# A change to a kernel

A Trainium2 kernel in raw Bass. Each change is traced through the code before it is run; then its result is given, and at the end why.

## The inputs

From the reference program:

~~~python
D_MODEL = 1024
BATCH = 1
SEQ = 1024
DEPTH = 1
CHUNK = 64
EPS = 1e-6
D_MIX = D_MODEL
CONV_K = 4
SSD_HEADS = 8
SSD_HEAD_DIM = 64
SSD_DIM = SSD_HEADS * SSD_HEAD_DIM
SSD_GROUPS = 2
SSD_STATE = 128
SSD_CONV_DIM = SSD_DIM + 2 * SSD_GROUPS * SSD_STATE
ATT_HEADS = 4
ATT_KV_HEADS = 2
ATT_HEAD_DIM = 64
ATT_DIM = ATT_HEADS * ATT_HEAD_DIM
ATT_KV_DIM = ATT_KV_HEADS * ATT_HEAD_DIM
WINDOW = 128
WIN_CHUNKS = WINDOW // CHUNK
GDN_HEADS = 4
GDN_HEAD_K = 64
GDN_HEAD_V = 64
GDN_KDIM = GDN_HEADS * GDN_HEAD_K
GDN_DIM = GDN_HEADS * GDN_HEAD_V
GDN_CONV_DIM = 2 * GDN_KDIM + GDN_DIM
FF = ((8 * D_MODEL // 3 + 255) // 256) * 256
IN_SIZES = (ATT_DIM, ATT_KV_DIM, ATT_KV_DIM,
            SSD_DIM, SSD_CONV_DIM, SSD_HEADS,
            GDN_CONV_DIM, GDN_DIM, GDN_HEADS, GDN_HEADS)
IN_COLS = sum(IN_SIZES)
GRID_W = 64
HEAD_DIM = 64
N_Q_HEADS = 8
N_KV_HEADS = 2
GQA_GROUP = N_Q_HEADS // N_KV_HEADS
ATTN_WIDTH = N_Q_HEADS * HEAD_DIM
Q_BLOCK = 128
CHUNK_2 = 128
def setup_inputs(seed=0):
    out = dict(first_inputs(seed))
    for name, value in second_inputs(seed + 1).items():
        if name != "x":
            out[name + "_2"] = value
    return out
def setup_inputs(seed=0):
    import zlib
    import numpy as np
    out = dict(_drawn_inputs(seed))
    spreads = {}
    factors = {'attn_sinks': 64.0,
     'ssd_conv_b': 5.304,
     'gdn_dt_bias': 33.688,
     'gdn_norm_w': 3.557,
     'norm_gain_2': 3.81,
     'q_gain_2': 8.0,
     'k_gain_2': 8.0,
     'ln_v_gain_2': 8.0,
     'ln_v_bias_2': 33.575,
     'b_spatial_2': 8.0,
     'b_merge_2': 8.0,
     'gdn_A_log': 8.0}
    for name, (base, spread) in spreads.items():
        noise = np.random.default_rng([zlib.crc32(name.encode()), seed]).standard_normal(out[name].shape)
        drawn = base * np.exp(spread * noise) if base else spread * noise
        out[name] = __import__('jax').numpy.asarray(drawn.astype(out[name].dtype))
    for name, factor in factors.items():
        out[name] = (out[name] * factor).astype(out[name].dtype)
    return out
~~~

## The kernel

This version passes the check below. Parts that the changes do not touch are left out, as marked.

~~~python
from contextlib import ExitStack
from itertools import islice
import numpy as np
import concourse.bass as bass
from concourse import mybir
F32 = mybir.dt.float32
F32R = mybir.dt.float32r
BF16 = mybir.dt.bfloat16
I32 = mybir.dt.int32
ALU = mybir.AluOpType
ACT = mybir.ActivationFunctionType
AX = mybir.AxisListType.X
P = 128
T = 1024
NT = T // P
# ... lines 16 to 25 left out
def consts_of_shapes():
    i = np.arange(P)
    ident = np.eye(P)
# ... lines 29 to 49 left out
def weight_units():
# ... lines 51 to 53 left out
        for s, kind in enumerate(kinds):
# ... lines 55 to 84 left out
    for _, _, _, _, parts, _ in DOWN:
        for p in PAIRS:
            ws.append(("ffn_w_down", None, p, parts))
# ... lines 88 to 93 left out
    for kind, j in [("v2", 0), ("ga", 0)] + [("vi", j) for j in range(4)] + [("ga", 1), ("u2", 0), ("u2", 1)]:
        second(kind, j)
    for kind, j in MERGED:
# ... lines 97 to 141 left out
def schedule(units):
    by = {u["kind"]: n for n, u in enumerate(units)}
# ... lines 144 to 147 left out
    def run(kinds, after=lambda kd: []):
        for kd in kinds:
            if kd not in begun:
                s.append(("unit", by[kd]))
            s.extend(sorted((x for d, x in late if d <= 0), key=lambda x: x[0] == "q2B"))
            late[:] = [(d - 1, x) for d, x in late if d > 0] + list(after(kd))
    def flush():
        s.extend([it for _, it in sorted(late, key=lambda x: x[0])])
        late.clear()
    s.append(("cols", 0))
# ... lines 158 to 178 left out
    def at(kind, c, lv=None):
# ... lines 180 to 206 left out
    begin([("q2", 4), ("q2", 0)],
          [],
          [("rows", (1, 1)), ("resid", (1, 1)), ("nsq", (2, 1)), ("norm", (2, 1)), ("load", 2)])
    run([("q2", j) for j in (4, 0, 1, 2, 3)], lambda kd: [(0, ("q2T", kd[1])), (1, ("q2B", kd[1]))])
# ... lines 211 to 229 stand in the diff
        run([("vi", j)], lambda kd: [(0, ("viT", kd[1]))])
    run([("ga", 1)])
    s.append(("ln", 0))
    run([("u2", 0), ("u2", 1)])
# ... lines 234 to 241 left out
    s.append(("sig", 0))
# ... lines 243 to 249 left out
    s.append(("splity", 7))
    s.append(("load", 4))
# ... lines 252 to 255 left out
def products_of(item):
    kind, a = item
    made = {"sa": ["bc0", "bc1"], "rk": ["kT", "qT"], "rj": ["kq0", "kq1"]}
    if kind in made:
# ... lines 260 to 266 left out
    return list(range({"cols": 1, "norm": 8, "mx": 8, "smT": 1, "acs": 1, "convT": 2, "zT": 2, "avT": 2, "q2T": 2, "q2B": 4, "v2T": 2, "viT": 2, "ln": 2, "a2x": 1, "a2v": 0 if kind != "a2v" or a[1] else 1, "a2o": 1,
                       "a2t": 1, "sp": 1, "c3": 1, "ly": 1, "uw": 1, "pa": 1, "sg": 1, "yo": 1, "yd": 1, "st": 1, "r1": 1, "r2": 1,
                       "ap": 2, "ao": 1}.get(kind, 0)))
def build_program(nc, a, out):
    ws, units = weight_units()
    unit_of = {u["kind"]: n for n, u in enumerate(units)}
    sched = schedule(units)
    made = [[x[1]] if x[0] == "unit" else [x[1][0]] if x[0] == "half" else [unit_of[x[1][0], x[1][1:3]]] if x[0] == "tk"
            else [x[1][0], x[1][0] + 1] for x in sched
# ... lines 276 to 285 stand in the diff
        if kind == "unit" or kind == "half" and j[1] == 0 or kind == "a2s":
            at_bank += at_bank % 2
            key, width = ("s", j) if kind == "a2s" else j if kind == "unit" else j[0], 2
        elif kind == "mul":
# ... lines 290 to 316 left out
        before = sorted({bank_last[b] for b in range(b0, b0 + width) if b in bank_last})
# ... lines 318 to 324 left out
    for x, it in enumerate(sched):
        kind, j = it
        if kind in ("unit", "half"):
# ... lines 328 to 338 left out
    for it in sched:
        kind, j = it
        if kind in ("unit", "half", "tk"):
# ... lines 342 to 344 left out
            if units[last_user[w]]["kind"] in EXTRA:
                job_of[w] = len(jobs)
                jobs.append(dict(key=w, slot=EXTRA[units[last_user[w]]["kind"]], user=last_user[w], freed=[]))
# ... lines 348 to 363 left out
        jobs.append(dict(key=key, slot=s0, user=user, freed=[jobs[x]["user"] for x in freed]))
# ... lines 365 to 368 left out
    for n, job in enumerate(jobs):
# ... lines 370 to 377 left out
    for it in sched:
        if it[0] == "tk" and it[1][2] < 3 and it == sched[place[unit_of[it[1][0], it[1][1:3]]]]:
            tok_count[unit_of[it[1][0], it[1][1:3]]] = len(tok_count) + 1
    quarter_jobs = [n for n, job in enumerate(jobs) if isinstance(job["key"], tuple)]
    hi_count_of = {n: x + 1 for x, n in enumerate(quarter_jobs)}
    def low_by(n):
        key = jobs[n]["key"]
        return "dve" if isinstance(key, tuple) and key[0] == "dm" and key[1] in (1, 2, 3, 5, 6) else "pool"
    def weight_op(n):
        key = jobs[n]["key"]
        return DOWN[key[1]][3] if key[0] == "dm" else (ADD, ADD, None, None, ADD, SUB, SUB)[MUL[key[1]]]
    def sum_maker(n):
        key = jobs[n]["key"]
# ... lines 391 to 394 left out
    for x, n in enumerate(y for y in quarter_jobs if weight_op(y) is not None):
        key, who = jobs[n]["key"], sum_maker(n)
# ... lines 397 to 401 left out
    for n in (ND * i + x for i in range(7) if DOWN[i][2] is not None for x in range(ND)):
        i, x = divmod(n, ND)
        sums_at.setdefault(ND * 4 + x if i == 5 else ND // 2 + 1 + x if i == 6 and x < 5 else n - 5, []).append(n)
# ... lines 405 to 409 left out
    for n, job in enumerate(jobs):
        at = max([at] + [place[k] for k in job["freed"]])
        if at < 0:
            first_jobs.append(n)
        else:
            jobs_at.setdefault(sched[at], []).append(n)
    stage_uses = {}
    for it in sched:
# ... lines 418 to 423 left out
    z_dram = nc.dram_tensor("z_spill", [T, 768], F32).ap()
    x1_dram = nc.dram_tensor("x1_spill", [T, D], F32).ap()
    x2_dram = nc.dram_tensor("x2_spill", [T, D], F32).ap()
    a_blocks = nc.dram_tensor("a_blocks", [NT, 4, 4, 32, 32], F32).ap()
    f_dram = nc.dram_tensor("f_spill", [16, P, 512], F32).ap()
    sig_dram = nc.dram_tensor("sig_spill", [STORED, P, 2 * T], F32).ap()
# ... lines 430 to 432 left out
    with ctx:
        def sem(name):
            return ctx.enter_context(nc.semaphore(name))
        def sbuf(name, shape, kb, dt=F32):
            return nc.alloc_sbuf_tensor_at(name, [P] + list(shape), dt, offset=SBUF_BASE + int(kb * 1024), align_bytes=8)
        hT = [sbuf("h_hi", [KD, T], 0, F32R), sbuf("h_lo", [KD, T], 32, F32R)]
# ... lines 439 to 444 left out
        ident = con[:, C_ID:C_ID + P]
# ... lines 446 to 455 left out
        sinkb = sbuf("sinkb", [4], 106.6875)
        ss = sbuf("ss", [NT], 106.75)
        rs = sbuf("rs", [NT], 106.8125)
        nv = sbuf("nv", [64], 106.875)
# ... lines 460 to 467 stand in the diff
        xin = sbuf("xin", [NT, D], 108)
        nsq = sbuf("nsq", [D], 176)
        BC = sbuf("BC", [4, T], 108)
        xs = sbuf("xs", [NT, 512], 124)
        Bt = sbuf("Bt", [NT, 256], 140)
        qkv = sbuf("qkv", [NT, 768], 148)
        aqT = sbuf("aqT", [2, T], 172)
        akT = sbuf("akT", [2, P + T], 180)
# ... lines 476 to 482 left out
        cin = sbuf("cin", [3 + T], 196)
        cacc = [sbuf(f"cacc{i}", [T], 200.5 + 4 * i) for i in range(2)]
# ... lines 485 to 531 left out
        f_at = {(p, m, t): sbuf(f"f{p}_{m}{t}", [512], f_home(p, m, t)[0]) for p in range(1, NF // 2) for m in range(2) for t in range(2)}
        f0 = sbuf("f0", [2, T], 156)
        f_at.update({(0, m, t): f0[:, m, 512 * t:512 * t + 512] for m in range(2) for t in range(2)})
        ring = [[sbuf(f"ring{i}_{k}", [512], (116, 120, 97, 101)[i] + 2 * k, F32R) for k in range(2)] for i in range(4)]
        sum_slots = [sbuf(f"fsum_early{n}", [512], 32 * (n % 2) + 4 * (n // 2)) for n in range(len(early_sums))]
        fsum = [sbuf(f"fsum{i}", [512], 212 + 2 * i) for i in range(2)]
        cmb = [[sbuf(f"cmb{q}_{i}", [4, 512], 108 + 16 * (1, 0, 2).index(q) + 8 * i, F32R) for i in range(2)] for q in range(3)]
        acc = sbuf("acc", [NT, D], 124)
        x1s = [sbuf("x1_first", [4, D], 188), sbuf("x1_second", [4, D], 172)]
        hfull = sbuf("hfull", [KD, T], 172)
        sg = [sbuf(f"sg{i}", [T], 204 + 4 * i) for i in range(2)]
        m1, m4, m3, ca = (sbuf(x, [512], 97 + 2 * i) for i, x in enumerate(("m1", "m4", "m3", "ca")))
# ... lines 544 to 551 left out
        aoT = sbuf("aoT", [4, T], 108)
        qp = sbuf("qp", [8, T], 124, F32R)
        kp = sbuf("kp", [2, 2, T], 156, F32R)
        vp = sbuf("vp", [NT, 2, P], 172, F32R)
        st2 = [sbuf(f"st2_{i}", [T], 180 + 4 * i) for i in range(2)]
        st2q = [sbuf(f"st2q_{i}", [T], 108 + 4 * i) for i in range(2)]
        tok = sbuf("tok", [NT, P], 188)
        sqs = sbuf("sqs", [NT, P], 180)
        rp1 = sbuf("rp1", [NT, P], 192)
        rope = sbuf("rope", [2, NT, P], 196)
        rp2 = sbuf("rp2", [NT, P], 204)
# ... lines 563 to 572 stand in the diff
        identr = sbuf("identr", [P], 105, F32R)
        vist = [sbuf(f"vist{i}", [T], 188 + 4 * i) for i in range(2)]
        wt = [sbuf("wt0", [512], 210), sbuf("wt1", [512], 220)]
        vv = sbuf("vv", [NT, 512], 172)
        vm = vv[:].rearrange("p c (i n) -> p c i n", i=4)
        uT = sbuf("uT", [4, T], 188)
        gaT0 = sbuf("gaT0", [T], 218.75)
        gaT1 = sbuf("gaT1", [T], 212)
# ... lines 581 to 585 left out
        quads = [sbuf(f"quad{i}", [2, T], (204, 172, 180, 212)[i]) for i in range(4)]
        quad_of = {kd: (n - 1) % 3 for n, kd in enumerate(MERGED) if n > 0}
        atT = [sbuf("at_hi", [4, T], 124, F32R), sbuf("at_lo", [4, T], 108, F32R)]
        gmT = [sbuf("gm_hi", [4, T], 140, F32R), sbuf("gm_lo", [4, T], 188, F32R)]
        yt = [sbuf(f"yt{i}", [T], 156 + 4 * i) for i in range(4)]
# ... lines 591 to 594 left out
        G = [ctx.enter_context(nc.psum_tensor(f"gemm{i}", [P, T], F32)) for i in range(2)]
# ... lines 596 to 606 left out
        N = {k: sem(k) for k in (
            "init_done", "masks_ready", "md_ready", "ss_ready", "diag_ready", "diag_scaled", "row_rs", "hi_ready", "conv_acc", "conv_act", "sm_abs", "sm_exp", "inv_done", "x_exp",
# ... lines 609 to 611 left out
            "ga_gated", "pt_used", "fold_ready", "tok_sq", "kx_ready", "ed_ready", "o_summed", "sq_ssd",
# ... lines 613 to 631 left out
        def unit_done(eng, n):
            kd = units[n]["kind"] if not isinstance(n, tuple) else (None,)
            if isinstance(n, tuple) and n[0] == "dm":
                _, i, x = n
# ... lines 636 to 645 left out
        def token_bank(name, h, c):
            return gemm_bank((name, h, c)) if c < 4 else S[prod[("tk", (name, h, 0, 1)), c - 4] % 4][:]
# ... lines 648 to 692 left out
        def scores_consumed(eng, h):
            gemm_consumed(eng, ("s", h))
# ... lines 695 to 733 left out
        def comb_low(eng, q, k):
            eng.wait_ge(N["comb_hi"], 4 * (1, 0, 2, 3, 4).index(q) + k + 1)
            _, _, _, x, dst = comb_of(q, k)
# ... lines 737 to 787 left out
        def side_product(eng, key):
            p = prod[key]
            eng.wait_ge(side_done[p % 4], p // 4 + 1)
            return S[p % 4]
        def side_consumed(eng, key):
            p = prod[key]
            eng.wait_ge(side_read[p % 4], p // 4 + 1)
        class Steps:
# ... lines 796 to 802 left out
            def frees(self, ins, key):
                p = prod[key]
                ins.then_inc(side_read[p % 4], 1)
                self.eng.wait_ge(side_read[p % 4], p // 4 + 1)
# ... lines 807 to 814 left out
            def frees_scores(self, ins, h):
                self.frees_gemm(ins, ("s", h))
        block = ctx.enter_context(nc.Block())
        def hslice(c):
            return slice(c * P, (c + 1) * P)
        def widen(ap, n):
            return ap.unsqueeze(2).to_broadcast([P, ap.shape[1], n])
        def h64(x):
            return x.rearrange("p (h d) -> p h d", d=64)
# ... lines 824 to 867 left out
        def _(sp):
# ... lines 869 to 924 left out
            for w in range(2, len(ws)):
# ... lines 926 to 948 left out
                if w in (down0 + 5, down0 + 12):
                    part = int(w == down0 + 12)
# ... lines 951 to 953 left out
                    for key, n in sorted(spilled.items(), key=lambda x: x[1]):
                        if n // 8 == part:
                            sp.dma_start(f_at[key][:], f_dram[n]).then_inc(f_in[part], 16)
# ... lines 957 to 959 left out
        def _(pool):
# ... lines 961 to 999 left out
            for it in sched:
# ... lines 1001 to 1006 left out
                if kind == "tk" and j[0] == "wo2" and j[2] == 3:
                    name, h, x, hf = j
                    part = slice(512 * h, 512 * h + 512)
# ... lines 1010 to 1084 left out
        def _(pe):
            mm, tr = nc.tensor.matmul, nc.tensor.transpose
# ... lines 1087 to 1091 left out
            def done(last, key):
                last.then_inc(side_done[prod[key] % 4], 1)
# ... lines 1094 to 1201 left out
            for it in sched:
# ... lines 1203 to 1329 left out
                elif kind in ("rk", "rj"):
                    c, z = j, j % 2
                    for key in products_of(it):
                        b = bank((it, key))
                        if key == "kT":
# ... lines 1335 to 1337 left out
                            for p in range(2):
                                tr(b[:, hslice(p)], qkv[:, c, 256 + p * P:256 + (p + 1) * P], ident)
                            for p in range(2):
                                last = tr(b[:, hslice(2 + p)], kb[z][:, hslice(p)], ident)
                        elif key == "qT":
                            for p in range(2):
                                last = tr(b[:, hslice(p)], qkv[:, c, hslice(p)], ident)
# ... lines 1345 to 1418 left out
                elif kind == "q2B":
                    pe.wait_ge(N["rope_done"], (j + 1) % 5 + 1)
                    for n in range(4):
                        b = bank((it, n))
                        for i in range(4):
                            last = tr(b[:, hslice(i)], rpd[:, 4 * (n % 2) + i, n // 2].rearrange("p a d -> p (a d)"), ident)
# ... lines 1425 to 1429 left out
                elif kind == "c3":
                    b = bank((it, 0))
                    (r1, t1), (r2, t2), _ = pair_of(3 + j // 4, j % 4)
# ... lines 1433 to 1436 left out
                elif kind == "a2s":
# ... lines 1438 to 1442 left out
                    banks_free(pe, ("s", j))
                    for s in range(2):
                        t = slice(s * 512, s * 512 + 512)
                        for part in range(2):
# ... lines 1447 to 1473 stand in the diff
                elif kind == "a2o":
                    side_consumed(pe, (("a2v", (j, 0)), 0))
# ... lines 1476 to 1486 stand in the diff
                    done(last, (it, 0))
                elif kind == "sp":
                    if j == 0:
                        pe.wait_ge(N["ln_done"], 1)
# ... lines 1491 to 1498 left out
        def _(act):
            step = Steps(act, act_step)
            af = nc.scalar.activation
            def tokens_copied(it, hf):
# ... lines 1503 to 1505 left out
                step.frees(af(tok_dest(it, hf), b[:].rearrange("p (c n) -> p c n", c=4), ACT.Copy), (it, hf))
# ... lines 1507 to 1510 left out
            def scaled_diag(stage, hf):
                act.wait_ge(N["row_rs"], 2 * stage + hf + 1)
                for c in range(4 * hf + 2, 4 * hf + 4):
                    step(af(diag[:, c, :], ident, ACT.Identity, scale=rs[:, c:c + 1]), "diag_scaled" if c % 2 else None)
            def squares(row, scratch, tiles, ready=lambda c: None):
                for c in tiles:
                    ready(c)
                    ins = af(scratch, row(c), ACT.Square, accum_out=ss[:, c:c + 1])
                    step(ins, "ss_ready" if c == tiles[-1] else None)
            def unit(n):
# ... lines 1521 to 1523 left out
                if kind == "conv":
# ... lines 1525 to 1530 left out
                    step(af(cin[:, 3:3 + T], g[:], ACT.Copy))
                    step.frees_gemm(af(buf[:], g[:], ACT.Identity, bias=cols[:, bcol:bcol + 1], scale=cols[:, wcol:wcol + 1]), n)
                    act.wait_ge(N["conv_acc"], j + 1)
                    step(af(BC[:, j - 4, :] if 4 <= j < 8 else buf[:], buf[:], ACT.Silu), "conv_act")
                elif kind == "sm":
# ... lines 1536 to 1538 left out
                    step.frees_gemm(af(buf[0:16, :], g[0:16, :], ACT.Copy), n)
                elif kind in ("z", "av", "q2", "v2", "vi"):
# ... lines 1541 to 1543 left out
                    f = {"z": ACT.Silu, "vi": ACT.Gelu_apprx_tanh}.get(kind, ACT.Copy)
                    step.frees_gemm(af(buf[:], g[:], f), n)
                elif kind == "aq":
                    gemm_product(act, n)
                    step.frees_gemm(af(aqT[:, j, :], g[:], ACT.Copy), n)
                elif kind == "ak":
                    gemm_product(act, n)
                    step(af(akT[0:64, 0, P:], g[0:64, :], ACT.Copy))
                    step.frees_gemm(af(akT[64:P, 1, P:], g[64:P, :], ACT.Copy), n)
# ... lines 1553 to 1559 left out
            def hi_of_quarter(n):
# ... lines 1561 to 1570 left out
                step(af(quarter(whi, slot), x, ACT.Copy), "w_quarter_hi")
            mul_before = [None]
            def block_hi(n):
# ... lines 1574 to 1581 left out
                x, y, _ = down_blocks(n)
# ... lines 1583 to 1593 left out
                step(af(ring[n % 4][0][:], x, ACT.Copy), "d_hi")
            def mul(j):
                n, i = j
                kind, before = units[n]["kind"][0], mul_before[0]
                def final(i):
                    m, t = mul_part((n, i))
                    count = 4 * pairs_before(n) + (2, 4, 5, 6).index(i) + 1
                    if units[n]["kind"] in MERGED:
# ... lines 1602 to 1604 left out
                        if kind in ("sga", "sgb"):
                            c = 88 + 8 * (kind == "sgb") + j + m
                            step(af(x, x, ACT.Sigmoid, bias=cols[:, c:c + 1]), "quad_ready")
# ... lines 1608 to 1620 left out
                if i in (0, 1, 3):
# ... lines 1622 to 1629 left out
                    if i == 0:
                        step.frees_gemm(af(dst, gemm_bank(j), ACT.Copy), j)
# ... lines 1632 to 1644 left out
            for it in sched:
# ... lines 1646 to 1656 left out
                elif kind == "comb":
# ... lines 1658 to 1661 left out
                    for k in range(4):
# ... lines 1663 to 1666 left out
                        _, _, _, x, dst = comb_of(j, k)
# ... lines 1668 to 1707 left out
                elif kind == "norm":
# ... lines 1709 to 1711 left out
                    for k in range(KD):
# ... lines 1713 to 1715 left out
                        step(af(hT[0][:, k, t], b[:], ACT.Identity, scale=cols[:, g0:g0 + 1]), "hi_ready")
                elif kind == "nk":
                    gemm_product(act, it)
                    step(af(hT[0][:, j, 0:512], gemm_bank(it), ACT.Identity, scale=cols[:, 80 + j:81 + j]), "hi_ready")
                elif kind == "mx":
                    for k in range(KD):
# ... lines 1722 to 1724 left out
                        step(af(dst, b[:], ACT.Copy) if gain is None else af(dst, b[:], ACT.Identity, scale=gain), "hi_ready")
                elif kind == "smT":
                    act.wait_ge(small_loaded, 16 * 7)
                    step(af(easm[:], alog[:], ACT.Exp))
                    act.wait_ge(N["sm_abs"], 1)
                    step(af(sm[2][:], sm[1][:], ACT.Exp, scale=-1.0), "sm_exp")
                elif kind == "acs":
                    act.wait_ge(N["sm_arg"], 1)
                    step(af(beta[:], sm[3][:, :, 8:12], ACT.Exp))
                    side_consumed(act, (it, 0))
                    step(af(eacs[:], nacs[:], ACT.Exp, scale=-1.0))
                    step(af(cd[:], cd[:], ACT.Exp), "eacs_ready")
# ... lines 1737 to 1749 left out
                elif kind == "as":
                    act.wait_ge(N["att_max"], j + 1)
                    g = gemm_bank(it)
                    for i in range(4):
                        ins = af(asb[:, i, :], g[:, 256 * i:256 * i + 256], ACT.Exp, bias=anm[:, i:i + 1], scale=0.125, accum_out=asum[:, i:i + 1])
# ... lines 1755 to 1758 left out
                    step(af(ads[:], ads[:], ACT.Exp), "att_exp")
                elif kind == "ap":
# ... lines 1761 to 1763 left out
                    step.frees(af(apT[:, 0:2], b[:].rearrange("p (i s n) -> p i s n", i=2, s=2), ACT.Copy), (it, 0))
                    b = side_product(act, (it, 1))
                    step.frees(af(apT[:, 2:4], b[:].rearrange("p (i s n) -> p i s n", i=2, s=2), ACT.Copy), (it, 1))
                elif kind == "pa":
# ... lines 1768 to 1771 left out
                    step.frees(af(Eg[z][:], four(b), ACT.Exp), (it, 0))
                    step(af(ed[:, c, 8:12], Eg[z][:, :, P - 1], ACT.Copy), "ed_ready")
                elif kind == "sa":
# ... lines 1775 to 1777 left out
                    for i in range(2):
                        b = side_product(act, (it, f"bc{i}"))
                        for h in range(4):
                            ins = af(E[z][:, 4 * i + h, :], b[:, hslice(h)], ACT.Exp, bias=nacs[:, c, 4 * i + h:4 * i + h + 1])
                            if h < 3:
                                step(ins)
                            else:
                                step.frees(ins, (it, f"bc{i}"))
                    step(af(ed[:, c, 0:8], E[z][:, :, P - 1], ACT.Copy), "ed_ready")
                elif kind == "st":
                    c, z = j, j % 2
                    act.wait_ge(N["gated"], c + 1)
                    for g in range(2):
                        t = slice(256 * g, 256 * g + 256)
                        step(af(mixs[z][:, t], xs[:, c, t], ACT.Square, accum_out=nss_s[:, c, g:g + 1]), "sq_ssd" if g else None)
                elif kind == "sn":
                    act.wait_ge(N["ssd_rs"], j + 1)
                    for c in range(4 * j, 4 * j + 4):
                        for g in range(2):
                            x = xs[:, c, 256 * g:256 * g + 256]
                            step(af(x, x, ACT.Identity, scale=nrs_s[:, c, g:g + 1]), "mix_ssd" if g else None)
                elif kind == "r2":
                    act.wait_ge(N["o_summed"], j + 1)
                    for h in range(4):
                        step(af(gsq[:], qkv[:, j, 64 * h:64 * h + 64], ACT.Square, accum_out=nss_g[:, j, h:h + 1]), "sq_gdn" if h == 3 else None)
                elif kind == "gx":
# ... lines 1804 to 1809 left out
                    for i, d in enumerate((X, XT)):
                        x = qkv[:, c, P * i:P * i + P].rearrange("p (h n) -> p h n", h=4)
                        for b in range(4):
                            n = slice(32 * b, 32 * b + 32)
                            m = con[:, C_B32 + 32 * b:C_B32 + 32 * b + 1]
                            step(af(d[z][:, :, n], x, ACT.Identity, scale=m), "x_exp" if i and b == 3 else None)
                elif kind == "rk":
# ... lines 1817 to 1822 left out
                    step(af(kv[0:64, :, 0, :], v[0:64, 0:2, :], ACT.Copy))
                    step(af(kv[64:P, :, 1, :], v[64:P, 0:2, :], ACT.Copy))
                    step.frees(af(kk[z][:], v[:, 2:4, :], ACT.Copy), (it, "kT"))
                elif kind == "uw":
                    b = side_product(act, (it, 0))
                    step.frees(af(uw[j % 2][:], b[:], ACT.Copy), (it, 0))
                elif kind == "load":
# ... lines 1830 to 1849 left out
                    elif j in (1, 2):
# ... lines 1851 to 1856 left out
                        act.wait_ge(x2_out[0], 16)
                        act.dma_start(rope[:].rearrange("p a c n -> p (a c n)"), a["con2"]).then_inc(rope_loaded, 16)
                        for i, name in enumerate(("q_gain_2", "k_gain_2")):
                            src = a[name]
# ... lines 1861 to 1867 stand in the diff
                            act.dma_start(bsp[64 * h:64 * h + 64], bass.AP(src.tensor, src.offset + h * P, [[0, 64], [2 * P, 4], [1, P]])).then_inc(ln_loaded, 16)
                        for i, name in enumerate(("ln_v_gain_2", "ln_v_bias_2")):
                            src = a[name]
                            act.dma_start(lnp[:, i, :], bass.AP(src.tensor, src.offset, [[0, P], [1, 512]])).then_inc(ln_loaded, 16)
# ... lines 1872 to 1878 left out
                elif kind == "q2B":
# ... lines 1880 to 1882 left out
                    for n in range(4):
# ... lines 1884 to 1886 left out
                        step(af(dst, b[:], ACT.Copy), "hi_ready")
                elif kind == "v2T":
                    for h in range(2):
                        b = side_product(act, (it, h))
                        dst = vp[:, 4 * h:4 * h + 4].rearrange("p c k (s d) -> p c k s d", s=2)[:, :, :, 0, :]
                        step(af(dst, b[:].rearrange("p (c k d) -> p c k d", c=4, k=2), ACT.Copy), "hi_ready")
                elif kind == "ln":
                    b = side_product(act, (it, 0))
                    step.frees(af(wsT[:, 0:4], b[:].rearrange("p (i n) -> p i n", i=4), ACT.Copy), (it, 0))
                    act.wait_ge(N["mean_done"], 1)
                    for c in range(NT):
# ... lines 1898 to 1922 stand in the diff
                        act.wait_ge(N["ga_gated"], 6)
                    else:
                        gemm_product(act, (last_merged, 1))
                        act.wait_ge(N["gb_used"], 8)
                    for k in range(4):
                        step(af((gmT if j else atT)[0][:, k, :], (uT if j else aoT)[:, k, :], ACT.Copy), "split_hi")
                elif kind == "splity":
# ... lines 1930 to 1932 left out
                    step(af(hT[0][:, j, :], yt[j % 4][:], ACT.Copy), "yT_hi")
                elif kind == "c2":
                    if j == 0:
                        side_consumed(act, (("a2t", NT - 1), 0))
                    act.wait_ge(N["c2_s"], j + 1)
                    step(af(cmb2[j // 4][0][:, j % 4, :], csum[j % 2][:], ACT.Copy), "c2_hi")
                elif kind == "c3":
                    (r1, t1), _, _ = pair_of(3 + j // 4, j % 4)
                    b = side_product(act, (it, 0))
                    step(af(hT[1][:, r1, t1], b[:], ACT.Copy), "hi_ready")
# ... lines 1943 to 1953 left out
                elif kind == "final":
                    act.wait_ge(N["rs_ready"], j + 1)
                    for c in range(4 * j, 4 * j + 4):
                        if c % 2 == 0:
                            act.wait_ge(N["ob_gained"], 8 + c + 1)
                            step(af(x2[:, c, :], x2[:, c, :], ACT.Identity, scale=rs[:, c:c + 1]))
# ... lines 1960 to 1965 left out
        def _(dve):
# ... lines 1967 to 1973 left out
            def rsqrt(dst, src, scale, name=None):
                x, t = nv[:, 0:src.shape[1]], nt_[:, 0:src.shape[1]]
                step(v.tensor_scalar(x, src, scale, EPS, ALU.mult, ALU.add))
# ... lines 1977 to 1983 left out
            def low(dst, b, hi, key=None, gain=None):
                hi_count[0] += 1
                dve.wait_ge(N["hi_ready"], hi_count[0])
                if gain is None:
                    ins = v.tensor_tensor(dst, b, hi, ALU.subtract)
                else:
                    ins = v.scalar_tensor_tensor(out=dst, in0=b, scalar=gain, in1=hi, op0=ALU.mult, op1=ALU.subtract)
                step.frees(ins, key)
# ... lines 1992 to 2004 left out
            def unit(n):
# ... lines 2006 to 2008 left out
                if kind == "conv":
                    m, buf = stage_of(kd)
                    gemm_consumed(dve, n)
                    for i in range(3):
                        wcol = i * 8 + j if j < 8 else 32 + i * 6 + j - 8
                        step(v.scalar_tensor_tensor(out=buf[:], in0=cin[:, i:i + T], scalar=cols[:, wcol:wcol + 1], in1=buf[:],
# ... lines 2015 to 2065 left out
            def mul(j):
# ... lines 2067 to 2069 left out
                def add(dst, x, op, last):
                    ins = v.tensor_tensor(dst, x, b, op)
# ... lines 2072 to 2138 left out
            def block_low(n):
# ... lines 2140 to 2142 left out
                x, y, _ = down_blocks(n)
# ... lines 2144 to 2146 left out
            def down_evict(i, c):
# ... lines 2148 to 2156 left out
                for t, h, op in adds:
                    x = acc[:, 4 * t + c, 512 * h:512 * h + 512]
                    ins = v.tensor_tensor(x, x, b, op)
# ... lines 2160 to 2175 left out
            for it in sched:
# ... lines 2177 to 2203 left out
                elif kind == "csum" and j in (0, 1, 3):
                    for k in range(4):
                        comb_source(dve, j, k)
                        x, y, op, dst, _ = comb_of(j, k)
                        step(v.tensor_tensor(dst, x, y, op), "comb_sum")
                elif kind == "csum":
                    for k in range(4):
                        comb_source(dve, j, k)
                        x, y, op, dst, _ = comb_of(j, k)
# ... lines 2213 to 2223 left out
                elif kind == "tk":
                    name, h, x, hf = j
                    part = slice(512 * h, 512 * h + 512)
                    for c in range(4 * hf, 4 * hf + 4) if x == 3 else ():
# ... lines 2228 to 2232 left out
                        else:
                            if (h, c) == (0, 0):
                                dve.wait_ge(x2_in, 32)
                            ins = v.tensor_tensor(ob[:, c, part], b, x2[:, c, part], ALU.add)
# ... lines 2237 to 2247 left out
                elif kind == "norm":
                    stage, hf = j
                    t = slice(hf * 512, hf * 512 + 512)
                    for k in range(KD):
                        b = side_product(dve, (it, k))
                        g0 = 64 + 8 * stage + k
                        if stage == 1:
                            hi_count[0] += 1
                            dve.wait_ge(N["hi_ready"], hi_count[0])
# ... lines 2257 to 2261 left out
                elif kind == "nk":
                    hi_count[0] += 1
                    dve.wait_ge(N["hi_ready"], hi_count[0])
# ... lines 2265 to 2366 left out
                elif kind == "ao":
                    b = side_product(dve, (it, 0))
                    for p in range(2):
                        o = atts[:, j, :].rearrange("p (k q d) -> p q k d", k=2, q=2)[:, p]
                        s = b[:, 0:256].rearrange("p (k q d) -> p q k d", k=2, q=2)[:, p]
                        ins = v.tensor_tensor(o, s, widen(aden[:, 2 * p:2 * p + 2], 64), ALU.mult)
                        if p == 0:
                            step(ins)
                        else:
                            step.frees(ins, (it, 0))
# ... lines 2377 to 2384 left out
                elif kind == "rk":
                    b = side_product(dve, (it, "qT"))
                    step.frees(v.tensor_copy(qT[:, j], b[:, 0:256].rearrange("p (a n) -> p a n", a=2)), (it, "qT"))
                elif kind == "rj":
                    c, z = j, j % 2
                    dve.wait_ge(N["ed_ready"], c + 1)
                    for p in range(2):
                        b = side_product(dve, (it, f"kq{p}"))
                        e = Eg[z][:, 2 * p:2 * p + 2, :].unsqueeze(2).to_broadcast([P, 2, 2, P])
                        step.frees(v.tensor_tensor(SQ[c][:, 2 * p:2 * p + 2], b[:].rearrange("p (h a n) -> p h a n", h=2, a=2), e, ALU.mult), (it, f"kq{p}"))
                elif kind == "sg":
# ... lines 2396 to 2399 left out
                    step.frees(v.tensor_tensor(E[z][:, 4:8, :], E[z][:, 4:8, :], over(b[:, P:2 * P], 4), ALU.mult), (it, 0))
# ... lines 2401 to 2425 left out
                elif kind == "ly":
                    c, lv = j
                    b = side_product(dve, (it, 0))
                    step.frees(v.tensor_tensor(Y[c % 3][:], four(b), over(con[:, C_LV + (lv - 5) * P:C_LV + (lv - 4) * P], 4), ALU.mult), (it, 0))
                elif kind == "lx":
# ... lines 2431 to 2433 left out
                    if lv == 5:
                        b = side_product(dve, (it, "x"))
                        step.frees(v.tensor_tensor(X[z][:], X[z][:], four(b), ALU.subtract), (it, "x"))
                    b = side_product(dve, (it, "t"))
                    step.frees(v.tensor_tensor(XT[z][:], XT[z][:], four(b), ALU.subtract), (it, "t"))
                elif kind == "r1":
# ... lines 2440 to 2443 left out
                    step.frees(v.tensor_tensor(h64(o1[:]), h64(b[:, 256:512]), widen(eacs[:, c, 8:12], 64), ALU.mult), (it, 0))
                elif kind == "r2":
# ... lines 2446 to 2448 left out
                    step.frees(v.tensor_tensor(tS[:], b[:, 256:512].rearrange("p (a n) -> p a n", a=2), over(blk, 2), ALU.mult), (it, 0))
# ... lines 2450 to 2452 left out
                elif kind == "yo":
# ... lines 2454 to 2459 left out
                    step.frees(v.tensor_tensor(h64(mixs[z][:]), h64(b[:]), widen(eacs[:, c, 0:8], 64), ALU.mult), (it, 0))
                    step(v.tensor_tensor(h64(Sst[:]), h64(Sst[:]), widen(cd[:, c, 0:8], 64), ALU.mult))
                elif kind == "yd":
                    b = side_product(dve, (it, 0))
                    m = mixs[j % 2][:]
                    step.frees(v.tensor_tensor(m, m, b[:], ALU.add), (it, 0))
                elif kind == "st":
                    b = side_product(dve, (it, 0))
                    step.frees(v.tensor_tensor(Sst[:], Sst[:], b[:], ALU.add), (it, 0))
# ... lines 2469 to 2485 left out
                elif kind == "v2T":
                    for h in range(2):
                        b = side_product(dve, (it, h))
                        d = vp[:, 4 * h:4 * h + 4].rearrange("p c k (s d) -> p c k s d", s=2)
                        low(d[:, :, :, 1, :], b[:].rearrange("p (c k d) -> p c k d", c=4, k=2), d[:, :, :, 0, :], (it, h))
                    for h in range(2):
                        r = slice(64 * h, 64 * h + 64)
                        for k in range(2):
                            step(v.tensor_copy(fold[r, 64 * k:64 * k + 64], ident[r, r]), "fold_ready" if h and k else None)
                elif kind == "ln":
                    b = side_product(dve, (it, 1))
                    step.frees(v.tensor_copy(wsT[:, 4:8], b[:].rearrange("p (i n) -> p i n", i=4)), (it, 1))
# ... lines 2498 to 2508 left out
                                                    op0=ALU.mult, op1=ALU.add), "ln_done" if c == NT - 1 else None)
                    gemm_consumed(dve, unit_of["ga", 1])
                    step(v.tensor_tensor(aoT[:, 1, :], aoT[:, 1, :], gaT1[:], ALU.mult), "ga_gated")
                elif kind == "a2s":
# ... lines 2513 to 2529 stand in the diff
                elif kind == "load" and j == 3:
                    gemm_consumed(dve, unit_of["ga", 0])
                    step(v.tensor_tensor(aoT[:, 0, :], aoT[:, 0, :], gaT0[:], ALU.mult), "ga_gated")
                    step(v.tensor_copy(identr[:], ident), "idr_ready")
# ... lines 2534 to 2542 left out
                elif kind == "c3":
                    (r1, t1), _, _ = pair_of(3 + j // 4, j % 4)
                    b = side_product(dve, (it, 0))
                    low(hT[0][:, r1, t1], b[:], hT[1][:, r1, t1], (it, 0))
                elif kind == "sp":
                    b = side_product(dve, (it, 0))
                    step.frees(v.tensor_tensor(vm[:, j], b[:].rearrange("p (i n) -> p i n", i=4), bsp[:], ALU.add), (it, 0))
# ... lines 2550 to 2564 left out
def kernel(**inputs):
# ... lines 2566 to 2577 left out
    out = nc.dram_tensor("out", (1, T, D), F32, kind="ExternalOutput").ap()
# ... lines 2579 to 2581 left out
~~~

## The check

Each version is built for the chip and then run in the instruction-level simulator with its race detector on. The run must end, and the outputs must be finite and agree with the reference within bounds. A version can fail by a data race, a semaphore race, a deadlock, NaN or inf, wrong values, a read of memory that it has not written, or a refusal by the build. The simulator fills memory that was never written with NaN and refuses most reads of bytes that still belong to an earlier tile.

## Change 1, to the kernel above

~~~diff
--- before.py
+++ after.py
@@ -211,19 +211,31 @@
     run([("v2", 0)], lambda kd: [(0, ("v2T", 0))])
     run([("ga", 0)])
     flush()
-    pairs = NT * 4
+    groups = 2 * NT
     def scores(n):
-        return [("a2s", n)] if n < 2 * pairs else []
+        return [("a2s", n)] if n < 4 * groups else []
     def exps(n):
-        return [("a2e", n)] if n < 2 * pairs else []
-    s += [("a2s", 0), ("a2s", 1), ("a2e", 0), ("a2s", 2), ("a2e", 1), ("a2s", 3), ("a2x", (0, 0)), ("a2e", 2),
-          ("a2x", (0, 1)), ("a2s", 4), ("a2e", 3)]
-    for m in range(pairs):
-        nxt = m + 1 < pairs
-        s += [("a2x", (m, 2))] + [("a2v", (m, 0)), ("a2x", (m, 3))] + exps(2 * m + 4) + [("a2v", (m, 1))] + scores(2 * m + 5)
-        s += [("a2x", (m + 1, 0))] * nxt + [("a2v", (m, 2))] + [("a2x", (m + 1, 1))] * nxt
-        s += [("a2v", (m, 3))] + exps(2 * m + 5) + scores(2 * m + 6)
-        s += [("a2t", m // 4 - 1)] * (m % 4 == 0 and m > 0) + [("a2o", m)]
+        return [("a2e", n)] if n < 4 * groups else []
+    def turned(n):
+        return [("a2x", (n // 8, n % 8))] if n < 8 * groups else []
+    s += scores(0) + scores(1)
+    for n in range(4):
+        s += exps(n) + scores(n + 2)
+    s += turned(0) + turned(1)
+    for g in range(groups):
+        ahead = 4 * g + 4
+        for k in range(8):
+            if k % 2 == 0 and k < 6:
+                s += exps(ahead + k // 2)
+            elif k == 5:
+                s += exps(ahead + 3)
+            x, v = turned(8 * g + k + 2), [("a2v", (g, k))]
+            s += v + x if k == 6 else x + v
+            if k % 2:
+                s += scores(ahead + (k + 3) // 2)
+            if k == 1 and g > 0:
+                s += [("a2t", (g - 1) // 2 - 1)] * (g % 2 and g > 1) + [("a2o", g - 1)]
+    s += [("a2t", NT - 2), ("a2o", groups - 1)]
     s += [("a2t", NT - 1), ("load", 3)]
     for j in range(4):
         s += [("c2", n) for n in range(3 * j, 3 * j + 3)]
@@ -276,10 +288,17 @@
             if x[0] == "unit" or x[0] in ("half", "tk") and x[1][-1] or x[0] == "mul" and x[1][1] == 0]
     assert sorted(sum(made, [])) == list(range(len(units)))
     prod, n = {}, 0
+    side_uses, turn = [0] * 4, 0
     for it in sched:
         for key in products_of(it):
-            prod[it, key] = n
-            n += 1
+            if it[0] == "a2v":
+                b = 3
+            elif it[0] in ("a2x", "a2o", "a2t"):
+                b, turn = turn % 3, turn + 1
+            else:
+                b, n = n % 4, n + 1
+            prod[it, key] = b + 4 * side_uses[b]
+            side_uses[b] += 1
     gemm_use, bank_last, bank_count, at_bank = {}, {}, [0] * 4, 0
     for it in sched:
         kind, j = it
@@ -460,8 +479,8 @@
         nt_ = sbuf("nt_", [64], 107.125)
         mean = sbuf("mean", [NT], 107.375)
         a2m = sbuf("a2m", [4], 107.4375)
-        a2d = sbuf("a2d", [8], 107.5)
-        a2r = sbuf("a2r", [2], 107.625)
+        a2d = sbuf("a2d", [12], 107.5)
+        a2r = sbuf("a2r", [4], 107.625)
         rs_res = sbuf("rs_res", [NT], 107.65625)
         rr = sbuf("rr", [64], 107.75)
         diag = sbuf("diag", [NT, P], 218.75)
@@ -563,10 +582,10 @@
         rpd = sbuf("rpd", [NT, 2, 2, 64], 208)
         fold = sbuf("fold", [P], 216)
         qkg = sbuf("qkg", [2, 64], 216.5)
-        Pb = [sbuf(f"Pb{i}", [T], 180 + 4 * i) for i in range(4)]
-        PT = [[sbuf(f"PT{i}_{k}", [512], 196 + 4 * i + 2 * k, F32R) for k in range(2)] for i in range(4)]
+        Pb = [sbuf(f"Pb{i}", [T], x) for i, x in enumerate((180, 184, 188, 192, 208, 97, 101))]
+        PT = [[sbuf(f"PT{i}_{k}", [512], 196 + 4 * i + 2 * k, F32R) for k in range(2)] for i in range(3)]
         ot = sbuf("ot", [512], 212)
-        ovt = [sbuf(f"ovt{i}", [256], 214 + i) for i in range(2)]
+        ovt = sbuf("ovt", [512], 214)
         cmb2 = [[sbuf(f"cmbs{q}_{i}", [4, 512], 124 + 16 * q + 8 * i, F32R) for i in range(2)] for q in range(3)]
         hF = [x[:].bitcast(F32) for x in hT]
         csum = [m1, ca]
@@ -1447,27 +1466,25 @@
                             last = mm(gemm_bank(("s", j))[:, t], qp[:, h, hslice(c)], kp[:, h // 4, part, t], start=part == 0, stop=part == 1)
                     last.then_inc(gemm_done[gemm_use["s", j][1]], 1)
                 elif kind == "a2x":
-                    m, q = j
+                    g, q = j
                     if q == 0:
-                        scores_consumed(pe, 2 * m)
-                        scores_consumed(pe, 2 * m + 1)
+                        for n in range(4):
+                            scores_consumed(pe, 4 * g + n)
                     b = bank((it, 0))
                     for i in range(4):
-                        last = tr(b[:, hslice(i)], Pb[(2 * m + i % 2) % 4][:, hslice(2 * q + i // 2)], ident)
+                        last = tr(b[:, hslice(i)], Pb[(4 * g + i) % 7][:, hslice(q)], ident)
                     done(last, (it, 0))
                 elif kind == "a2v":
-                    m, q = j
+                    g, q = j
                     if j == (0, 0):
                         for s in range(2):
                             side_consumed(pe, (("v2T", 0), s))
-                    key = ("a2v", (m, 0)), 0
+                    key = ("a2v", (g, 0)), 0
                     b = bank(key) if q == 0 else S[prod[key] % 4]
                     side_consumed(pe, (("a2x", j), 0))
-                    for i in range(2):
-                        for part in range(2):
-                            last = mm(b[:, 0:256], vp[:, 2 * q + i, m % 4 // 2, :], PT[q][part][:, 256 * i:256 * i + 256],
-                                      start=q == 0 and i == 0 and part == 0, stop=q == 3 and i == 1 and part == 1)
-                    if q < 3:
+                    for part in range(2):
+                        last = mm(b[:], vp[:, q, g % 2, :], PT[(8 * g + q) % 3][part][:], start=q == 0 and part == 0, stop=q == 7 and part == 1)
+                    if q < 7:
                         last.then_inc(N["pt_used"], 1)
                     else:
                         done(last, key)
@@ -1476,11 +1493,11 @@
                     if j == 0:
                         pe.wait_ge(N["fold_ready"], 1)
                     b = bank((it, 0))
-                    for i in range(2):
-                        last = mm(b[:, hslice(i)], ovt[j % 2][:, hslice(i)], fold[:], start=True, stop=True)
+                    for i in range(4):
+                        last = mm(b[:, 64 * i:64 * i + 64], ovt[:, hslice(i)], fold[:, 0:64], start=True, stop=True)
                     done(last, (it, 0))
                 elif kind == "a2t":
-                    side_consumed(pe, (("a2o", 4 * j + 3), 0))
+                    side_consumed(pe, (("a2o", 2 * j + 1), 0))
                     b = bank((it, 0))
                     for i in range(4):
                         last = tr(b[:, hslice(i)], ot[:, hslice(i)], ident)
@@ -1861,7 +1878,7 @@
                             act.dma_start(qkg[:, i, :], bass.AP(src.tensor, src.offset, [[0, P], [1, 64]])).then_inc(rope_loaded, 16)
                     elif j == 3:
                         side_consumed(act, (("a2t", NT - 1), 0))
-                        side_product(act, (("a2v", (NT * 4 - 1, 0)), 0))
+                        side_product(act, (("a2v", (2 * NT - 1, 0)), 0))
                         act.dma_start(wsr[:], a["w_spatial_2"].rearrange("g i j -> i g j")).then_inc(ln_loaded, 16)
                         src = a["b_spatial_2"]
                         for h in range(2):
@@ -1898,25 +1915,27 @@
                         step(af(lsq[:], vv[:, c, :], ACT.Square, bias=mean[:, c:c + 1], accum_out=ss[:, c:c + 1]), "ln_sq")
                 elif kind == "a2e":
                     act.wait_ge(N["a2_max"], j + 1)
-                    if j >= 4:
-                        side_product(act, (("a2x", (j // 2 - 2, 3)), 0))
+                    if j >= 7:
+                        side_product(act, (("a2x", ((j - 7) // 4, 7)), 0))
                     g = scores_product(act, j)
-                    step.frees_scores(af(Pb[j % 4][:], g[:], ACT.Exp, bias=a2m[:, j % 4:j % 4 + 1], scale=-1.0,
-                                         accum_out=a2d[:, j % 8:j % 8 + 1]), j)
+                    step.frees_scores(af(Pb[j % 7][:], g[:], ACT.Exp, bias=a2m[:, j % 4:j % 4 + 1], scale=-1.0,
+                                         accum_out=a2d[:, j % 12:j % 12 + 1]), j)
                 elif kind == "a2x":
-                    m, q = j
-                    if m > 0 and q < 3:
-                        act.wait_ge(N["pt_used"], 3 * (m - 1) + q + 1)
-                    elif m > 0:
-                        side_product(act, (("a2v", (m - 1, 0)), 0))
+                    n = 8 * j[0] + j[1]
+                    if n >= 3:
+                        g, q = (n - 3) // 8, (n - 3) % 8
+                        if q < 7:
+                            act.wait_ge(N["pt_used"], 7 * g + q + 1)
+                        else:
+                            side_product(act, (("a2v", (g, 0)), 0))
                     b = side_product(act, (it, 0))
-                    step(af(PT[q][0][:], b[:], ACT.Copy), "hi_ready")
-                elif kind == "a2v" and j[1] == 3:
+                    step(af(PT[n % 3][0][:], b[:], ACT.Copy), "hi_ready")
+                elif kind == "a2v" and j[1] == 7:
                     key = ("a2v", (j[0], 0)), 0
-                    if j[0] >= 2:
-                        side_product(act, (("a2o", j[0] - 2), 0))
+                    if j[0] >= 1:
+                        side_product(act, (("a2o", j[0] - 1), 0))
                     b = side_product(act, key)
-                    step.frees(af(ovt[j[0] % 2][:], b[:, 0:256], ACT.Copy), key)
+                    step.frees(af(ovt[:], b[:], ACT.Copy), key)
                 elif kind == "split4":
                     if j == 0:
                         gemm_product(act, (last_merged, 0))
@@ -2513,17 +2532,16 @@
                     g = scores_product(dve, j)
                     step(v.tensor_reduce(a2m[:, j % 4:j % 4 + 1], g[:], axis=AX, op=ALU.min), "a2_max")
                 elif kind == "a2x":
-                    q = j[1]
+                    q = (8 * j[0] + j[1]) % 3
                     b = side_product(dve, (it, 0))
                     low(PT[q][1][:], b[:], PT[q][0][:], (it, 0))
                 elif kind == "a2o":
-                    h = 2 * j % 8
-                    for i in range(2):
-                        scores_consumed(dve, 2 * j + i)
-                    step(v.reciprocal(a2r[:], a2d[:, h:h + 2]))
+                    h = 4 * j % 12
+                    for i in range(4):
+                        scores_consumed(dve, 4 * j + i)
+                    step(v.reciprocal(a2r[:], a2d[:, h:h + 4]))
                     b = side_product(dve, (it, 0))
-                    step.frees(v.tensor_tensor(h64(ot[:, h * 64:h * 64 + P]), b[:, 0:256].rearrange("p (h n) -> p h n", h=2)[:, :, 0:64],
-                                               widen(a2r[:], 64), ALU.mult), (it, 0))
+                    step.frees(v.tensor_tensor(h64(ot[:, 256 * (j % 2):256 * (j % 2) + 256]), h64(b[:, 0:256]), widen(a2r[:], 64), ALU.mult), (it, 0))
                 elif kind == "a2t":
                     b = side_product(dve, (it, 0))
                     step.frees(v.tensor_copy(aoT[:, :, hslice(j)], b[:].rearrange("p (i n) -> p i n", i=4)), (it, 0))
~~~

### Trace

1. The diff, hunk by hunk.
 - Schedule: 32 pairs become 16 groups of four heads, with new orders for `a2s`, `a2e`, `a2x`, `a2v`, `a2o` and `a2t`.
 - `prod`: `a2v` takes side bank 3, `a2x`/`a2o`/`a2t` rotate over banks 0 to 2, others over four; the value is bank + 4 × use.
 - `a2d` goes from 8 to 12 floats, `a2r` from 2 to 4.
 - `Pb` has seven buffers (new at 208, 97, 101), `PT` three, `ovt` one of 512.
 - PE: `a2x` transposes four heads of one key tile, `a2v` multiplies 512 columns over eight steps, `a2o` folds four heads.
 - ACT: new waits for `load` 3, `Pb`, `PT` and `ovt`.
 - DVE: `PT` index, and the reciprocal and scaling of four heads.

2. Small spaces. `a2d` starts at 107.5 KiB = 110080 B and takes 48 B, to 110128; `a2r` starts at 110208 and takes 16 B, to 110224; `rs_res` starts at 107.65625 KiB = 110240. `ovt` is 2048 B, 214 to 216 KiB, and `fold` starts at 216. These do not overlap.

3. Score and exp order. Before the loop come scores 0 to 5 and exps 0 to 3. In group g, exp 4g+4 is at k=0, 4g+5 at k=2, 4g+6 at k=4 and 4g+7 at k=5; scores 4g+6, 4g+7, 4g+8 and 4g+9 follow k=1, 3, 5 and 7. Each score n needs exp n-2 to free its half of G, and that exp always stands earlier. The last group asks for 64 and above, which `if n < 4 * groups` drops.

4. `Pb` reuse. Exp 4g+7 reuses the slot of exp 4g and waits for `("a2x", ((j - 7) // 4, 7))`, which is (g, 7). At k=5 the exp precedes that `a2x` in the list. Does ACT wait on something that needs ACT? PE has no work for `a2e`, and `a2x` (g, 7) needs only the bank last used by (g, 4), whose ACT copy is at k=2 and DVE low part follows. PE reaches it, so this closes. `Pb[4]` overlaps `rpd`; the PE reads of `rpd` finish before the ACT copies of the `q2B` products. For 97 to 105 KiB the earlier users are left out in part; `m1` and `ca` return in `c2`, after DVE has seen the last `a2x`.

5. `PT` reuse. Turn n waits for `a2v` turn n-3: `pt_used` at 7g+q+1, or the group's done product for q=7. PE increments seven times a group, so (1, 0) gives 8 = 7·1+0+1. Turn 11 = (1, 3) waits for (1, 0), value 8, which stands earlier. DVE writes the low half after `hi_ready`, hence after the same wait. Closed.

6. Values. `a2v` multiplies `vp[:, q, g % 2, :]` by 4 × 128 columns, 512 fp32, one bank; `start` only at q=0, `stop` at q=7. In bank 3 nothing else is placed meanwhile, so the accumulate bits, which the Trainium skill (PSUM page) says a `first_mm` clears over the whole bank, stay. `a2o` makes four single matmuls with `start=True`; none accumulates later. `fold[:, 0:64]` adds the hi and lo halves into query × 64, matching `h64(b[:, 0:256])`.

7. `a2d` reuse. Exp 4g+8 overwrites the slots of group g-1, read by DVE at `a2o` (g-1). Exp 4g+8 waits on `a2_max` 4g+9, incremented by DVE after that reciprocal. Closed. `ovt`: ACT for (g, 7) waits for PE's `a2o` (g-1), which stands at k=1 of group g.

8. `a2t` positions, run by hand. The line is `[("a2t", (g - 1) // 2 - 1)] * (g % 2 and g > 1)`. For g=3 it gives 0, for g=5 1, for g=13 5, for g=15 (14 // 2) - 1 = 6. Each requires `a2o` 2c+1: for c=6 that is `a2o` 13, placed in g=14. So the loop alone emits 0 to 6. After it stands `s += [("a2t", NT - 2), ("a2o", groups - 1)]`, and NT-2 = 6. The item `("a2t", 6)` is therefore in the schedule twice; is that harmless?

9. `prod[it, key] = b + 4 * side_uses[b]` is a dictionary keyed by item. The second visit overwrites the first, while `side_uses` counts both. Between the two, the rotation sees: first `a2t` at turn t, `a2o` 14 at t+1, then `a2x` (15, 4) to (15, 7) at t+2 to t+5, and the second `a2t` at t+6. Since t+6 and t agree mod 3, both fall in bank b. If the first is use u, turn t+3 is u+1 and the second is u+2. The stored value is b + 4(u+2).

10. At the first occurrence DVE runs `side_product(dve, (it, 0))`, which waits `side_done[b]` ≥ u+3. The body of `bank` is left out. If it waits for all earlier readings of the bank, PE at the first occurrence needs `side_read[b]` ≥ u+2 when only u readings can exist, and PE stops there. If PE did proceed, its `done` brings `side_done[b]` to u+1 only.

11. Could PE alone supply the other two increments? Use u+1 is `a2x` (15, 5). PE must first pass `a2v` (15, 2) and (15, 3) plus, at k=2, (15, 4); the latter waits `side_consumed` for their `a2x`. `a2x` (15, 4) is freed by DVE in `low`, which stands after the blocked `a2t` on DVE's queue. Thus `a2v` (15, 4) cannot start, and the second `a2t`, after it, is never reached. DVE waits for PE and PE for DVE, under either form of `bank`.

12. Weighing. Buffer reuse, spaces and arithmetic close where printed; the prior users of 97 to 105 KiB stay partly open. The duplicated `("a2t", 6)` makes a wait in group 15 that no later increment can meet, on every schedule, and it is met before any output is written. The forecast is a deadlock.

Verdict before the run: it deadlocks (chance of passing: 3 in 100).

### Result

The version deadlocked.

~~~text
DeadlockException: Deadlock detected!
simulate(): machine quiescent with 15 timeline(s) still parked — deadlock:
  Core 0: DVE waits for PE, PE waits for DVE.
  Core 0: DVE is stuck at I-24229 (TensorCopy, kernel.py:2547): side_done0 (Sem125) is 131 and must be >= 134. PE I-12003 (Matmult, kernel.py:1503) would add 1, but comes 3 instructions after I-12000, where PE is stuck; 10 more instructions would add to it.
  Core 0: PE is stuck at I-12000 (Matmult, kernel.py:1503): side_read0 (Sem129) is 131 and must be >= 133. DVE I-24229 (TensorCopy, kernel.py:2547) would add 1, but DVE is stuck at it; 10 more instructions would add to it.
  Core 0: PL is stuck at I-2504 (EventSemaphore, just before kernel.py:1046): side_read2 (Sem131) is 130 and must be >= 133. DVE I-24242 (TensorTensor, kernel.py:2007) would add 1, but comes 7 instructions after I-24229, where DVE i
~~~

## Trying a fix

Steps 8 to 11 found this fault, `("a2t", 6)` emitted twice. With u = 131, DVE's `side_done0` wait for 134 is u+3 and PE's `side_read0` wait for 133 is u+2; both counters stand at 131. The repair keeps the loop's copy, before `a2o` 14 rewrites `ot`.

~~~diff
--- before.py
+++ after.py
@@ -236,5 +236,5 @@
             if k == 1 and g > 0:
                 s += [("a2t", (g - 1) // 2 - 1)] * (g % 2 and g > 1) + [("a2o", g - 1)]
-    s += [("a2t", NT - 2), ("a2o", groups - 1)]
+    s += [("a2o", groups - 1)]
     s += [("a2t", NT - 1), ("load", 3)]
     for j in range(4):
~~~

Each `a2t` now stands once: 0 to 6 in the loop, 7 after `a2o` 15, so every stored bank use has its own done and read. `a2o` 15 takes bank 0 and `a2t` 7 bank 1 in the rotation. No space total changes. The remaining risk is a race at 97 to 105 KiB or a fault in the tail that the deadlock hid; the printed waits there close, so a pass is likelier. Chance of passing: 85 in 100.

The patched version passed the check.

The pass confirms that the second `("a2t", 6)` was the fault and that no further one lay behind it in this check; the patched version was not run on a chip. The patch cures: it drops one surplus schedule item and gives up neither overlap nor any part of the change. The race at 97 to 105 KiB, which the forecast named as a remaining risk, did not appear; some earlier users of that space are left out, so the printed lines alone do not rule it out.

## Why change 1 failed

A counting wait can be met only by increments that do not stand behind it; the rule comes from the code and the message. Before the change the loop emitted `a2t` 0 to 6, through `m // 4 - 1`, and the tail only `NT - 1`, so each stored use number was that of a single visit. The same waits would hang a chip (not run there).

The trace in hindsight. One detail of step 11 is false: PE need not pass `a2v` (15, 3) before `a2x` (15, 5), since at k=3 `s += v + x if k == 6 else x + v` places the `a2x` first. Its conclusion stands, because `a2v` (15, 4) still waits for DVE's reading of `a2x` (15, 4) and stands before the second `a2t`. Steps 8 and 9 decided it. Step 10 left open what the left-out body of `bank` waits for; PE, stuck at the first matmul of the first `("a2t", 6)` on `side_read0` ≥ 133, settles that it waits for all earlier readings. The doubt in step 4 about earlier users of 97 to 105 KiB is settled for the simulator alone, since the patched version keeps those `Pb` addresses.

To carry over. When a change touches a schedule that emits items both in a loop and in a tail, list the indices that each emits. Where use numbers are stored in a dictionary keyed by item, a duplicate makes its first visit wait for a later use's count.
